# A change to a kernel

A Trainium2 kernel in Tile. Each change is traced through the code before it is run; then its result is given, and at the end why.

## The inputs

From the reference program:

~~~python
D_MODEL = 2048
BATCH = 1
SEQ = 256
DEPTH = 1
CHUNK = 64
GLA_HEADS = 4
GLA_DK = 128
GLA_DV = 256
GLA_QK = GLA_HEADS * GLA_DK
GLA_V = GLA_HEADS * GLA_DV
GLA_LORA = 16
GLA_TAU = 16.0
RWKV_HEADS = 16
RWKV_HD = 64
RWKV_W = RWKV_HEADS * RWKV_HD
DECAY_LORA = 96
AAA_LORA = 96
GATE_LORA = 256
GN_EPS = 64e-5
N_BRANCH = 2
D_FF = 5632
NORM_EPS = 1e-6
GLA_SPLITS = (GLA_QK, GLA_QK, GLA_V, GLA_V, GLA_LORA)
GLA_IN = 2 * GLA_QK + 2 * GLA_V + GLA_LORA
RWKV_SPLITS = (RWKV_W, RWKV_W, RWKV_W, DECAY_LORA, AAA_LORA, GATE_LORA)
RWKV_IN = 3 * RWKV_W + DECAY_LORA + AAA_LORA + GATE_LORA
D_IN = GLA_IN + RWKV_IN + N_BRANCH * D_MODEL
BRANCH_IN = GLA_V + RWKV_W
kernel_name = "hybrid_gla_rwkv7_macaron_block"
_first_inputs = setup_inputs
_narrow_inputs = setup_inputs
~~~

The reference program's inputs, by name, type and shape:

~~~text
x: float32 [1, 256, 2048]
ffn1_norm: float32 [1, 2048]
ffn1_wg: float32 [1, 2048, 5632]
ffn1_wu: float32 [1, 2048, 5632]
ffn1_wd: float32 [1, 5632, 2048]
mix_norm: float32 [1, 2048]
w_in: float32 [1, 2048, 10704]
gla_w_a2: float32 [1, 16, 512]
gla_b_a: float32 [1, 512]
gla_gn_w: float32 [1, 256]
rwkv_mu: float32 [1, 3520]
rwkv_w0: float32 [1, 1024]
rwkv_w_w2: float32 [1, 96, 1024]
rwkv_a0: float32 [1, 1024]
rwkv_w_a2: float32 [1, 96, 1024]
rwkv_w_g2: float32 [1, 256, 1024]
rwkv_k_k: float32 [1, 1024]
rwkv_k_a: float32 [1, 1024]
rwkv_r_k: float32 [1, 16, 64]
rwkv_lnx_w: float32 [1, 1024]
rwkv_lnx_b: float32 [1, 1024]
gate_b: float32 [1, 4096]
w_branch: float32 [1, 2048, 2048]
w_out: float32 [1, 2048, 2048]
ffn2_norm: float32 [1, 2048]
ffn2_wg: float32 [1, 2048, 5632]
ffn2_wu: float32 [1, 2048, 5632]
ffn2_wd: float32 [1, 5632, 2048]
final_norm: float32 [2048]
~~~

## The kernel

This version passes the check below.

~~~python
import math
from contextlib import ExitStack, contextmanager
import numpy as np
import concourse.bacc as bacc
import concourse.bass as bass
import concourse.tile as tile
from concourse import mybir
from concourse._compat import with_exitstack
from concourse.bass_utils import run_bass_kernel_spmd
F32 = mybir.dt.float32
F32R = mybir.dt.float32r
U8 = mybir.dt.uint8
AF = mybir.ActivationFunctionType
ALU = mybir.AluOpType
AX = mybir.AxisListType
P = 128
SEQ = 256
D = 2048
D_FF = 5632
CH = 64
NB = 512
NT = SEQ // P
EPS = 1e-6
GN_EPS = 64e-5
DECAY = math.exp(-0.5)
Q_OFF, K_OFF, V_OFF, R_OFF, A_OFF = 0, 512, 1024, 2048, 3072
RR_OFF, RK_OFF, RV_OFF, LORA_OFF, GATE_OFF = 3088, 4112, 5136, 6160, 6608
C_ID, C_ME, C_MO, C_MI, C_EYE, C_BLK, C_SCAN, C_SEL = 0, 128, 192, 256, 320, 384, 512, 1024
C_MSK = 1026
C_N = C_MSK + 12 * 64
LEVELS = (1, 2, 4, 8, 16, 32)
R_F1, R_MIX, R_F2, R_W0, R_A0, R_KK, R_KA, R_RK = 0, 16, 32, 48, 56, 64, 72, 80
R_MUR, R_MUK, R_BA, R_MUW, R_MUA, R_MUG = 88, 96, 104, 108, 109, 110
R_N = 112
def constants():
    c = np.zeros((P, C_N), np.float32)
    i = np.arange(P)
    s = i % CH
    t = np.arange(CH)
    c[:, C_ID:C_ID + P] = np.eye(P)
    strict = (s[:, None] < t[None, :]).astype(np.float32)
    low = (i < CH)[:, None]
    c[:, C_ME:C_ME + CH] = np.where(low, -strict, strict)
    c[:, C_MO:C_MO + CH] = np.where(low, strict, -strict)
    c[:, C_MI:C_MI + CH] = s[:, None] <= t[None, :]
    c[:, C_EYE:C_EYE + CH] = s[:, None] == t[None, :]
    c[:, C_BLK:C_BLK + P] = (i[:, None] // CH) == (i[None, :] // CH)
    c[:, C_SCAN:C_SCAN + 512] = (np.arange(512) % CH != 0)[None, :]
    c[:, C_SEL:C_SEL + 2] = (i[:, None] // CH) == np.arange(2)[None, :]
    for n, w in enumerate(LEVELS):
        same = (s[:, None] // (2 * w)) == (t[None, :] // (2 * w))
        row = same & ((s[:, None] // w) % 2 == 1) & ((t[None, :] // w) % 2 == 0)
        col = same & ((s[:, None] // w) % 2 == 0) & ((t[None, :] // w) % 2 == 1)
        c[:, C_MSK + 2 * n * CH:C_MSK + (2 * n + 1) * CH] = row
        c[:, C_MSK + (2 * n + 1) * CH:C_MSK + (2 * n + 2) * CH] = col
    return c
@with_exitstack
def block_kernel(ctx, tc, A, out, dbg=None):
    nc = tc.nc
    PSUM, DRAM = bass.MemoryType.PSUM, bass.MemoryType.DRAM
    const = ctx.enter_context(tc.tile_pool(name="const", bufs=1))
    actp = ctx.enter_context(tc.tile_pool(name="actp", bufs=1))
    small = ctx.enter_context(tc.tile_pool(name="small", bufs=4))
    tiny = ctx.enter_context(tc.tile_pool(name="tiny", bufs=4))
    dram = ctx.enter_context(tc.tile_pool(name="dram", bufs=1, space=DRAM))
    pmm = ctx.enter_context(tc.tile_pool(name="pmm", bufs=4, space=PSUM))
    psm = ctx.enter_context(tc.tile_pool(name="psm", bufs=4, space=PSUM))
    cnt = [0]
    def nm(s):
        cnt[0] += 1
        return f"{s}_{cnt[0]}"
    def mk(pool, shape, tag, dtype=F32, bufs=None):
        return pool.tile(shape, dtype, tag=tag, name=nm(tag), bufs=bufs)
    def h2(shape):
        return mk(small, shape, "h2")
    def tn(shape, tag, bufs=2):
        return mk(tiny, shape, tag, bufs=bufs)
    def pst(shape):
        return mk(psm, shape, "ps")
    def tap(name, ap):
        if dbg and name in dbg:
            nc.sync.dma_start(dbg[name], ap)
    @contextmanager
    def phase(name):
        with tc.tile_pool(name=name, bufs=1, reuse_waits="tile") as pool:
            yield pool
    def mm(*args, **kw):
        tc.keep_in_program_order(nc.tensor.matmul(*args, **kw))
    def tr(*args):
        tc.keep_in_program_order(nc.tensor.transpose(*args))
    now, side = [0.0], []
    def later(gen, delay=0.0):
        side.append([now[0] + delay, len(side), gen])
    def step(task):
        wait = next(task[2], None)
        if wait is None:
            side.remove(task)
        else:
            task[0] = max(task[0], now[0] - 3.0) + wait
    def tick(us):
        now[0] += us
        for task in sorted(side, key=lambda a: a[0]):
            if task[0] <= now[0]:
                step(task)
    def drain(until=None):
        while side and not (until and until()):
            step(min(side, key=lambda a: a[0]))
    cst = const.tile([P, C_MSK], F32, name="cst")
    msk = const.tile([P, 2 * len(LEVELS), CH], U8, name="msk")
    vec = const.tile([P, R_N], F32, name="vec")
    nc.sync.dma_start(cst[:, 0:P], A["c_f32"][:, 0:P])
    ident = cst[:, C_ID:C_ID + P]
    eye = cst[:, C_EYE:C_EYE + CH]
    blk = cst[:, C_BLK:C_BLK + P]
    scanm = cst[:, C_SCAN:C_SCAN + 512]
    mu = A["rwkv_mu"][0]
    def vectors():
        rows = h2([P, P])
        nc.gpsimd.memset(rows, 0.0)
        for r0, src in (
            (R_F1, A["ffn1_norm"][0]),
            (R_MIX, A["mix_norm"][0]),
            (R_F2, A["ffn2_norm"][0]),
            (R_W0, A["rwkv_w0"][0]),
            (R_A0, A["rwkv_a0"][0]),
            (R_KK, A["rwkv_k_k"][0]),
            (R_KA, A["rwkv_k_a"][0]),
            (R_RK, A["rwkv_r_k"][0].rearrange("h d -> (h d)")),
            (R_MUR, mu[0:1024]),
            (R_MUK, mu[1024:2048]),
            (R_BA, A["gla_b_a"][0]),
            (R_MUG, mu[3264:3520]),
        ):
            v = src.rearrange("(r c) -> r c", c=P)
            nc.gpsimd.dma_start(rows[r0:r0 + v.shape[0], :], v)
        nc.gpsimd.dma_start(rows[R_MUW:R_MUW + 2, 0:96], mu[3072:3264].rearrange("(r c) -> r c", c=96))
        pv = pst([P, P])
        tr(pv[:, 0:R_N], rows[0:R_N, :], ident[0:R_N, 0:R_N])
        nc.vector.tensor_copy(vec, pv[:, 0:R_N])
    def col(r, n=P):
        return vec[0:n, r:r + 1]
    wpool = {}
    def wload(parts, width):
        raw = mk(wpool["pool"], [P, 4, NB], "raw", bufs=wpool["raw"])
        for src, off, n in parts:
            nc.sync.dma_start(raw[:, :, off:off + n], src.rearrange("(k p) n -> p k n", p=P))
        res = []
        for h in range(2):
            hi = mk(wpool["pool"], [P, 2, NB], "hi", F32R, wpool["split"])
            lo = mk(wpool["pool"], [P, 2, NB], "lo", F32R, wpool["split"])
            src = raw[:, 2 * h:2 * h + 2, 0:width]
            with tc.high_priority():
                nc.scalar.copy(hi[:, :, 0:width], src)
                nc.vector.tensor_sub(lo[:, :, 0:width], src, hi.bitcast(F32)[:, :, 0:width])
            for k in range(2):
                res.append((hi[:, k, 0:width], lo[:, k, 0:width]))
        return res
    def linear(xhl, nk, wsrc, width=NB):
        ps = [mk(pmm, [P, NB], "pm") for _ in range(NT)]
        for kg in range(nk // 4):
            for j, (hi, lo) in enumerate(wload(wsrc(kg * 4 * P), width)):
                kt = 4 * kg + j
                for t in range(NT):
                    xh, xl = xhl(kt, t)
                    o = ps[t][:, 0:width]
                    mm(o, xh, hi, start=kt == 0, stop=False)
                    mm(o, xh, lo, start=False, stop=False)
                    mm(o, xl, hi, start=False, stop=kt == nk - 1)
                tick(6 * width / 2400)
        return ps
    def cols(w, c0, n=NB):
        return lambda r0: [(w[r0:r0 + 4 * P, c0:c0 + n], 0, n)]
    def rsqrt(dst, ss, scale, eps):
        v = tn(list(ss.shape), "rsv")
        h = tn(list(ss.shape), "rsh")
        nc.vector.tensor_scalar(v, ss, scale, eps, ALU.mult, ALU.add)
        nc.gpsimd.memset(h, -0.5)
        nc.gpsimd.tensor_tensor(dst, v, h, ALU.pow)
    def split(hi, lo, src):
        nc.scalar.copy(hi, src)
        nc.vector.tensor_sub(lo, src, hi.bitcast(F32))
    class Normed:
        def __init__(self, x, g0):
            self.x, self.g0, self.done = x, g0, 0
            self.part = tn([P, NT, 4], "part")
            self.rinv = tn([P, NT], "rinv")
            if g0 is not None:
                self.xh = mk(actp, [P, D // P, SEQ], "xh", F32R)
                self.xl = mk(actp, [P, D // P, SEQ], "xl", F32R)
        def stats(self, c):
            for t in range(NT):
                sq = h2([P, NB])
                nc.scalar.activation(sq, self.x[:, t, c * NB:(c + 1) * NB], AF.Square,
                                     accum_out=self.part[:, t, c:c + 1])
            if c == 3:
                ss = tn([P, NT], "ss")
                nc.vector.tensor_reduce(ss, self.part, AX.X, ALU.add)
                rsqrt(self.rinv, ss, 1.0 / D, EPS)
        def block(self, c):
            x, xh, xl = self.x, self.xh, self.xl
            for kt in range(4 * c, 4 * c + 4, 2):
                yield 1.0
                ps = pst([P, 2, SEQ])
                for j in range(2):
                    for t in range(NT):
                        tr(ps[:, j, t * P:(t + 1) * P], x[:, t, (kt + j) * P:(kt + j + 1) * P], ident)
                for j in range(2):
                    g = col(self.g0 + kt + j)
                    nc.scalar.activation(xh[:, kt + j, :], ps[:, j, :], AF.Copy, scale=g)
                    nc.vector.scalar_tensor_tensor(
                        xl[:, kt + j, :], ps[:, j, :], g, xh.bitcast(F32)[:, kt + j, :], ALU.mult, ALU.subtract)
            self.stats(c)
            self.done += 1
        def __call__(self, kt, t):
            drain(lambda: self.done > kt // 4)
            return self.xh[:, kt, t * P:(t + 1) * P], self.xl[:, kt, t * P:(t + 1) * P]
    def transposed(srcs, hi, lo):
        for t in range(NT):
            yield 2.0
            ps = pst([P, 4, P])
            for j in range(4):
                tr(ps[:, j, :], srcs[t][:, j * P:(j + 1) * P], ident)
            split(hi[:, :, t * P:(t + 1) * P], lo[:, :, t * P:(t + 1) * P], ps)
    def of(tiles):
        def get(kt, t):
            drain(lambda: len(tiles) > kt // 4)
            hi, lo = tiles[kt // 4]
            return hi[:, kt % 4, t * P:(t + 1) * P], lo[:, kt % 4, t * P:(t + 1) * P]
        return get
    def ffn(pool, x, xT, wg, wu, wd, then):
        for b0, nb in ((0, 4), (4, 4), (8, 3)):
            hid = []
            def hidden(hs):
                hi, lo = mk(pool, [P, 4, SEQ], "hid", F32R, 12), mk(pool, [P, 4, SEQ], "hid", F32R, 12)
                yield from transposed(hs, hi, lo)
                hid.append((hi, lo))
            for b in range(b0, b0 + nb):
                pg = linear(xT, 16, cols(wg, b * NB))
                pu = linear(xT, 16, cols(wu, b * NB))
                hs = []
                for t in range(NT):
                    s = h2([P, NB])
                    nc.scalar.activation(s, pg[t], AF.Silu, scale=xT.rinv[:, t:t + 1])
                    nc.vector.scalar_tensor_tensor(s, pu[t], xT.rinv[:, t:t + 1], s, ALU.mult, ALU.mult)
                    hs.append(s)
                later(hidden(hs))
            xhl = of(hid)
            for c in range(D // NB):
                pd = linear(xhl, 4 * nb, cols(wd[b0 * NB:(b0 + nb) * NB], c * NB))
                for t in range(NT):
                    xs = x[:, t, c * NB:(c + 1) * NB]
                    nc.vector.scalar_tensor_tensor(xs, pd[t], 0.5, xs, ALU.mult, ALU.add)
                if b0 == 8:
                    then(c)
    xd = dram.tile([P, NT, D], F32, name="xd")
    with phase("f1") as f1:
        wpool.update(pool=f1, raw=4, split=5)
        x = mk(f1, [P, NT, D], "x")
        for h in range(4):
            for t in range(NT):
                hs = slice(h * NB, (h + 1) * NB)
                nc.sync.dma_start(x[:, t, hs], A["x"][0, t * P:(t + 1) * P, hs])
        vectors()
        n1 = Normed(x, R_F1)
        for c in range(4):
            later(n1.block(c))
        n2 = []
        def to_mixer(c):
            if not n2:
                n2.append(Normed(x, R_MIX))
            later(n2[0].block(c), 1.5)
        ffn(f1, x, n1, A["ffn1_wg"][0], A["ffn1_wu"][0], A["ffn1_wd"][0], to_mixer)
        nc.gpsimd.dma_start(cst[:, P:C_MSK], A["c_f32"][:, P:C_MSK])
        mf = mk(f1, [P, 2 * len(LEVELS), CH], "hid", F32, 12)
        nc.gpsimd.dma_start(mf.rearrange("p a b -> p (a b)"), A["c_f32"][:, C_MSK:C_N])
        nc.vector.tensor_copy(msk, mf)
        tap("x1", x)
        nc.gpsimd.dma_start(xd, x)
        xT = n2[0]
        rinv = xT.rinv
        w_in = A["w_in"][0]
        def lora_cols(r0):
            return [(w_in[r0:r0 + 4 * P, A_OFF:A_OFF + 16], 0, 16),
                    (w_in[r0:r0 + 4 * P, LORA_OFF:LORA_OFF + 448], 16, 448)]
        lora_ps = linear(xT, 16, lora_cols, 464)
    mixer = ExitStack()
    mw = mixer.enter_context(phase("mw"))
    wpool.update(pool=mw, raw=3, split=3)
    mg = mixer.enter_context(phase("mg"))
    def ot():
        return mk(mg, [P, 4, SEQ], "ot", F32R, 6)
    def rowscaled(ps, width=NB):
        res = []
        for t in range(NT):
            s = h2([P, NB])
            nc.scalar.activation(s[:, 0:width], ps[t][:, 0:width], AF.Copy, scale=rinv[:, t:t + 1])
            res.append(s)
        return res
    def chan_major(dsts, srcs, scale=1.0):
        for t in range(NT):
            yield 2.0
            ps = pst([P, 4, P])
            for j in range(4):
                tr(ps[:, j, :], srcs[t][:, j * P:(j + 1) * P], ident)
            j = 0
            for d in dsts:
                n = d.shape[1]
                nc.scalar.mul(d[:, :, t * P:(t + 1) * P], ps[:, j:j + n, :], scale)
                j += n
    def shifted(d, p, m, n=P):
        nc.vector.tensor_sub(d[0:n, 1:SEQ], p[0:n, 0:SEQ - 1], p[0:n, 1:SEQ])
        nc.vector.tensor_scalar(d[0:n, 0:1], p[0:n, 0:1], -1.0, None, ALU.mult)
        nc.vector.scalar_tensor_tensor(p[0:n], d[0:n], m, p[0:n], ALU.mult, ALU.add)
    lora = const.tile([P, 4, SEQ], F32, name="lora")
    gla_a = tn([16, SEQ], "gla_a", 1)
    w_lo, a_lo, g_lo = lora[0:96, 0, :], lora[0:96, 1, :], lora[:, 2:4, :]
    def low_rank(tok):
        for t in range(NT):
            yield 2.0
            ps = pst([P, 4, P])
            psa = pst([P, P])
            tr(ps[0:96, 0, :], tok[t][:, 16:112], ident)
            tr(ps[0:96, 1, :], tok[t][:, 112:208], ident)
            tr(ps[:, 2, :], tok[t][:, 208:336], ident)
            tr(ps[:, 3, :], tok[t][:, 336:464], ident)
            tr(psa[0:16, :], tok[t][:, 0:16], ident)
            ts = slice(t * P, (t + 1) * P)
            nc.scalar.copy(lora[0:96, 0:2, ts], ps[0:96, 0:2, :])
            nc.scalar.copy(lora[:, 2:4, ts], ps[:, 2:4, :])
            nc.scalar.copy(gla_a[:, ts], psa[0:16, :])
        for j, (r, n) in enumerate(((R_MUW, 96), (R_MUA, 96), (R_MUG, P), (R_MUG + 1, P))):
            shifted(h2([P, SEQ]), lora[:, j, :], col(r, n), n)
        nc.scalar.activation(w_lo, w_lo, AF.Tanh)
        nc.scalar.activation(g_lo, g_lo, AF.Sigmoid)
        tap("lora", lora)
    later(low_rank(rowscaled(lora_ps, 464)))
    oglaT = []
    gpx = ExitStack()
    gp = gpx.enter_context(phase("gla"))
    def g1(shape, tag, bufs=1):
        return mk(gp, shape, tag, F32, bufs)
    gk, gq, kdec = g1([P, 4, SEQ], "gk"), g1([P, 4, SEQ], "gq"), g1([P, NT, 4, P], "kdec")
    la, mn = g1([P, 4, SEQ], "la"), g1([P, 4, SEQ], "mn")
    et, gss, gri = g1([P, 16], "et"), g1([P, 8], "gss"), g1([P, 8], "gri")
    wa2, gnw = g1([16, 512], "wa2"), g1([P, 256], "gnw")
    nc.gpsimd.dma_start(wa2, A["gla_w_a2"][0])
    nc.gpsimd.dma_start(gnw, A["gla_gn_w"][0].partition_broadcast(P))
    gv, gr, og = [], [], []
    def gla_keys(tok):
        yield from chan_major([gk], tok)
        for hp in range(2):
            yield 1.0
            ps = pst([P, 2, SEQ])
            for j in range(2):
                h = 2 * hp + j
                mm(ps[:, j, :], wa2[:, h * P:(h + 1) * P], gla_a, start=True, stop=True)
                b = col(R_BA + h)
                nc.scalar.activation(la[:, h, :], ps[:, j, :], AF.Abs, bias=b)
                nc.vector.tensor_scalar(mn[:, h, :], ps[:, j, :], b, 0.0, ALU.add, ALU.min)
        nc.scalar.activation(la, la, AF.Exp, scale=-1.0)
        nc.vector.tensor_scalar(la, la, 1.0, None, ALU.add)
        nc.scalar.activation(la, la, AF.Ln)
        nc.vector.tensor_sub(mn, mn, la)
        for hp in range(2):
            hs = slice(2 * hp, 2 * hp + 2)
            nc.vector.tensor_tensor_scan(la[:, hs, :].rearrange("p h t -> p (h t)"), scanm,
                                         mn[:, hs, :].rearrange("p h t -> p (h t)"), 0.0, ALU.mult, ALU.add)
        cum4 = la.rearrange("p h (c s) -> p (h c) s", s=CH)
        nc.scalar.activation(et, cum4[:, :, CH - 1], AF.Exp, scale=1.0 / 16)
        mn4 = mn.rearrange("p h (c s) -> p (h c) s", s=CH)
        nc.vector.tensor_sub(mn4, cum4[:, :, CH - 1:CH].to_broadcast([P, 16, CH]), cum4)
        nc.scalar.activation(mn, mn, AF.Exp, scale=1.0 / 16)
        nc.vector.tensor_mul(gk, gk, mn)
        yield 18.0
        for t in range(NT):
            ps = pst([P, 4, P])
            for h in range(4):
                tr(ps[:, h, :], gk[:, h, t * P:(t + 1) * P], ident)
            nc.scalar.copy(kdec[:, t], ps)
            yield 1.0
    def gla_out():
        og.extend(g1([P, NT, NB], "og", 2) for _ in range(2))
        state = None
        for c in range(4):
            t, r0 = c // 2, (c % 2) * CH
            new = g1([P, 4, 256], "gst", 2)
            for hp in range(2):
                yield 1.0
                ps = pst([P, 2, 256])
                for j in range(2):
                    h = 2 * hp + j
                    mm(ps[:, j, :], kdec[r0:r0 + CH, t, h, :], gv[hp][r0:r0 + CH, t, j * 256:(j + 1) * 256],
                       start=True, stop=True)
                if state is None:
                    nc.scalar.copy(new[:, 2 * hp:2 * hp + 2, :], ps)
                else:
                    for j in range(2):
                        h = 2 * hp + j
                        nc.vector.scalar_tensor_tensor(new[:, h, :], state[:, h, :], et[:, 4 * h + c:4 * h + c + 1],
                                                       ps[:, j, :], ALU.mult, ALU.add)
            state = new
            yield 1.0
            for hp in range(2):
                yield 1.0
                ps = pst([P, 2, 256])
                for j in range(2):
                    h = 2 * hp + j
                    mm(ps[r0:r0 + CH, j, :], gq[:, h, c * CH:(c + 1) * CH], state[:, h, :], start=True, stop=True)
                nc.vector.tensor_copy(og[hp][r0:r0 + CH, t, :].rearrange("p (j v) -> p j v", j=2), ps[r0:r0 + CH])
        tap("gla_o0", og[0])
        each = [(hp, t, j, 4 * hp + 2 * t + j, slice(j * 256, (j + 1) * 256))
                for hp in range(2) for t in range(NT) for j in range(2)]
        for hp, t, j, i, cs in each:
            nc.scalar.activation(h2([P, 256]), og[hp][:, t, cs], AF.Square, accum_out=gss[:, i:i + 1])
        rsqrt(gri, gss, 1.0 / 256, EPS)
        for hp, t, j, i, cs in each:
            nc.vector.scalar_tensor_tensor(og[hp][:, t, cs], og[hp][:, t, cs], gri[:, i:i + 1], gnw, ALU.mult, ALU.mult)
    def gla_gated():
        for hp in range(2):
            nc.vector.tensor_mul(og[hp], og[hp], gr[hp])
            hi, lo = ot(), ot()
            yield from transposed([og[hp][:, t, :] for t in range(NT)], hi, lo)
            oglaT.append((hi, lo))
        tap("gla_T0", oglaT[0][0].bitcast(F32))
    later(gla_keys(rowscaled(linear(xT, 16, cols(w_in, K_OFF)))))
    later(chan_major([gq], rowscaled(linear(xT, 16, cols(w_in, Q_OFF))), 128 ** -0.5))
    for res, off, func in ((gv, V_OFF, AF.Copy), (gr, R_OFF, AF.Silu)):
        for i in range(2):
            ps = linear(xT, 16, cols(w_in, off + i * NB))
            v = g1([P, NT, NB], "gvr", 4)
            for t in range(NT):
                nc.scalar.activation(v[:, t, :], ps[t], func, scale=rinv[:, t:t + 1])
            res.append(v)
        if res is gv:
            later(gla_out(), 2.0)
    drain()
    for _ in gla_gated():
        pass
    E, O = slice(0, CH), slice(CH, P)
    ROWS = (E, O)
    orwT = []
    def c4(a):
        return a.rearrange("p (c s) -> p c s", s=CH)
    def bc(a, n=4):
        return a.unsqueeze(1).to_broadcast([a.shape[0], n, a.shape[1]])
    def rt(shape, tag, bufs=2, dtype=F32):
        return mk(rw, shape, tag, dtype, bufs)
    half = []
    def rwkv_in(hh):
        rk = [rt([P, 2, SEQ], "rkr", 6) for _ in range(2)]
        later(chan_major(rk, rowscaled(linear(xT, 16, cols(w_in, RK_OFF + hh * NB)))))
        rr = [rt([P, 2, SEQ], "rkr", 6) for _ in range(2)]
        later(chan_major(rr, rowscaled(linear(xT, 16, cols(w_in, RR_OFF + hh * NB)))))
        ps = linear(xT, 16, cols(w_in, RV_OFF + hh * NB))
        rv, vp = rt([P, NT, NB], "rv"), [rt([P, NB], "vp", 2) for _ in range(NT)]
        for t in range(NT):
            nc.scalar.activation(rv[:, t, :], ps[t], AF.Copy, scale=rinv[:, t:t + 1])
        nc.vector.memset(vp[0][0:1, :], 0.0)
        for t in range(NT):
            nc.gpsimd.dma_start(vp[t][1:P, :], rv[0:P - 1, t, :])
        nc.gpsimd.dma_start(vp[1][0:1, :], rv[P - 1:P, 0, :])
        muv = rt([P, NB], "muv", 1)
        nc.gpsimd.dma_start(muv, mu[2048 + hh * NB:2048 + (hh + 1) * NB].partition_broadcast(P))
        for t in range(NT):
            nc.vector.tensor_sub(vp[t], vp[t], rv[:, t, :])
            nc.vector.tensor_mul(vp[t], vp[t], muv)
        for t in range(NT):
            nc.vector.tensor_add(rv[:, t, :], rv[:, t, :], vp[t])
        tap(f"rv{hh}", rv)
        half.append((rk, rr, rv, ot(), ot()))
    def lane(first):
        for p in range(first, 8, 2):
            while len(half) <= p // 4:
                yield 1.0
            rk, rr, rv, hi, lo = half[p // 4]
            pl = p % 4
            yield from pair(p // 4, pl, rk[pl // 2][:, pl % 2, :], rr[pl // 2][:, pl % 2, :], rv, hi, lo)
            finished.append(p)
            if all(i in finished for i in range(4 * (p // 4), 4 * (p // 4) + 4)):
                orwT.append((hi, lo))
    finished = []
    W = 1.9
    def pair(hh, pl, rk, rr, rv, hi, lo):
        p = 4 * hh + pl
        ch = slice(p * P, (p + 1) * P)
        ww, wa, wg2 = rt([96, P], "ww"), rt([96, P], "wa"), rt([P, 2, P], "wg2")
        nc.gpsimd.dma_start(ww, A["rwkv_w_w2"][0][:, ch])
        nc.gpsimd.dma_start(wa, A["rwkv_w_a2"][0][:, ch])
        nc.gpsimd.dma_start(wg2, A["rwkv_w_g2"][0][:, ch].rearrange("(k p) n -> p k n", p=P))
        lns = []
        for name in ("rwkv_lnx_w", "rwkv_lnx_b"):
            ln = rt([P, CH], name)
            v = A[name][0][ch].rearrange("(e d) -> e d", d=CH)
            for e in range(2):
                nc.gpsimd.dma_start(ln[ROWS[1 - e]], v[e, :].partition_broadcast(CH))
            lns.append(ln)
        def et_(tag):
            return rt([P, SEQ], tag, 1)
        shifted(rt([P, SEQ], "sh", 1), rk, col(R_MUK + p))
        shifted(rt([P, SEQ], "sh", 1), rr, col(R_MUR + p))
        kk, rn = et_("kk"), et_("rn")
        nc.vector.tensor_scalar(kk, rk, col(R_KK + p), None, ALU.mult)
        nc.scalar.activation(rn, kk, AF.Square)
        yield 2 * W
        ps = pst([P, 2, SEQ])
        mm(ps[:, 0, :], ww, w_lo, start=True, stop=True)
        mm(ps[:, 1, :], wa, a_lo, start=True, stop=True)
        psn = pst([P, SEQ])
        mm(psn, blk, rn, start=True, stop=True)
        pt, at, pi = et_("pt"), et_("at"), et_("pi")
        nc.scalar.activation(pt, ps[:, 0, :], AF.Sigmoid, bias=col(R_W0 + p))
        nc.scalar.activation(at, ps[:, 1, :], AF.Sigmoid, bias=col(R_A0 + p))
        nc.vector.tensor_scalar(rn, psn, 1e-24, None, ALU.max)
        nc.scalar.activation(rn, rn, AF.Sqrt)
        nc.vector.tensor_tensor_scan(pi, scanm[:, 0:SEQ], pt, 0.0, ALU.mult, ALU.add)
        nc.vector.reciprocal(rn, rn)
        nc.scalar.activation(pt, pi, AF.Exp, scale=-DECAY)
        nc.scalar.activation(pi, pi, AF.Exp, scale=DECAY)
        pc = rt([P, 4], "pc")
        nc.vector.tensor_copy(pc, c4(pt)[:, :, CH - 1])
        nc.vector.tensor_mul(kk, kk, rn)
        nc.vector.tensor_scalar(rn, at, -1.0, col(R_KA + p), ALU.add, ALU.mult)
        nc.vector.scalar_tensor_tensor(rk, rn, 1.0, rk, ALU.add, ALU.mult)
        nc.vector.tensor_mul(at, at, kk)
        nc.vector.scalar_tensor_tensor(rn, rr, col(R_RK + p), rk, ALU.mult, ALU.mult)
        tap(f"kk{p}", kk)
        tap(f"km{p}", rk)
        tap(f"pt{p}", pt)
        kr = rt([P, 4, 2, CH], "kr")
        bk = rt([P, 4, 2, CH], "bk")
        for e, r in enumerate(ROWS):
            nc.vector.tensor_mul(kr[r, :, 1 - e, :], c4(rr)[r], c4(pt)[r])
            nc.vector.tensor_mul(kr[r, :, e, 1:CH], c4(kk)[r, :, 1:CH], c4(pt)[r, :, 0:CH - 1])
            nc.vector.tensor_copy(kr[r, :, e, 0:1], c4(kk)[r, :, 0:1])
            nc.vector.tensor_mul(bk[r, :, e, :], c4(at)[r], c4(pi)[r])
            nc.vector.tensor_mul(bk[r, :, 1 - e, :], c4(rk)[r], c4(pi)[r])
        uv = rt([P, 2, 4, CH], "uv")
        for e in range(2):
            for par in range(2):
                src = rv[par * CH:(par + 1) * CH, :, pl * P + e * CH:pl * P + (e + 1) * CH]
                nc.gpsimd.dma_start(uv[ROWS[1 - e], e, :, :].rearrange("s (t r) d -> s t r d", r=2)[:, :, par, :], src)
        yield 10.0
        def quads(ps, lhs, rhs):
            for c in range(4):
                for e, r in enumerate(ROWS):
                    mm(ps[r, c, :], lhs(e, r, c), rhs(e, r, c), start=True, stop=True)
        def own(a):
            return lambda e, r, c: a[r, c, :]
        ak = rt([P, 2, 4, CH], "ak")
        lt = rt([P, 2, 4, P], "lt")
        for e, r in enumerate(ROWS):
            ps = pst([P, 4, P])
            for c in range(4):
                mm(ps[:, c, :], bk[r, c].rearrange("p a s -> p (a s)"),
                                 kr[r, c].rearrange("p a s -> p (a s)"), start=True, stop=True)
            m = (C_ME, C_MO)[e]
            ck, cr = e * CH, (1 - e) * CH
            nc.vector.tensor_mul(ak[:, e], ps[:, :, ck:ck + CH], bc(cst[:, m:m + CH]))
            nc.vector.tensor_mul(lt[:, e, :, cr:cr + CH], ps[:, :, cr:cr + CH], bc(cst[:, C_MI:C_MI + CH]))
        yield W / 2
        for e, r in enumerate(ROWS):
            ps = pst([P, 4, CH])
            for c in range(4):
                tr(ps[:, c, :], bk[r, c].rearrange("p a s -> p (a s)"), ident[r, r])
            nc.scalar.copy(lt[:, e, :, e * CH:(e + 1) * CH], ps)
        psb = pst([P, 4])
        for c in range(4):
            cs = slice(c * CH, (c + 1) * CH)
            for e, r in enumerate(ROWS):
                mm(psb[ROWS[1 - e], c:c + 1], rn[r, cs], cst[r, C_SEL + e:C_SEL + e + 1], start=True, stop=True)
        bon = rt([P, 4], "bon")
        nc.vector.tensor_copy(bon, psb)
        tap(f"bon{p}", bon)
        yield W
        wp = rt([P, 4, CH], "wp")
        ps = pst([P, 4, CH])
        quads(ps, lambda e, r, c: kr[r, c, e, :], lambda e, r, c: ident[r, r])
        nc.scalar.copy(wp, ps)
        ps = pst([P, 4, CH])
        quads(ps, lambda e, r, c: ak[ROWS[1 - e], e, c, :], lambda e, r, c: uv[ROWS[1 - e], e, c, :])
        for e, r in enumerate(ROWS):
            nc.scalar.mul(uv[r, e], ps[r], -1.0)
        xx, xt = rt([P, 4, CH], "xx"), rt([P, 4, CH], "xt")
        def lvl(n, tr, r=slice(0, P)):
            return bc(msk[r, 2 * n + tr, :])
        def nt(e, r, c):
            return ak[r, e, c, :]
        flat = "p c s -> p (c s)"
        nc.vector.tensor_copy(xt, bc(eye))
        for e, r in enumerate(ROWS):
            nc.vector.copy_predicated(xt[r], lvl(0, 1, r), ak[r, e])
        nc.vector.transpose(xx.rearrange(flat), xt.rearrange(flat))
        for n in range(1, len(LEVELS)):
            ps = pst([P, 4, CH])
            quads(ps, nt, own(xx))
            y1 = rt([P, 4, CH], "y1")
            nc.scalar.copy(y1, ps)
            yield W
            ps = pst([P, 4, CH])
            quads(ps, own(xt), own(y1))
            nc.vector.copy_predicated(xx, lvl(n, 0), ps)
            if n < len(LEVELS) - 1:
                nc.vector.transpose(xt.rearrange(flat), xx.rearrange(flat))
            yield W
        ps = pst([P, 4, P])
        quads(ps, own(xx), lambda e, r, c: lt[r, e, c, :])
        for e, r in enumerate(ROWS):
            nc.scalar.copy(lt[r, e], ps[r])
        yield W
        ps = pst([P, 4, P])
        quads(ps, own(wp), lambda e, r, c: lt[r, e, c, :])
        for e, r in enumerate(ROWS):
            nc.vector.tensor_sub(kr[r, :, e, :], bc(eye[r, :]), ps[r, :, e * CH:(e + 1) * CH])
            nc.vector.tensor_sub(kr[r, :, 1 - e, :], kr[r, :, 1 - e, :], ps[r, :, (1 - e) * CH:(2 - e) * CH])
        yl = rt([P, 4, CH], "yl")
        st = None
        for c in range(4):
            yield W
            psf = [pst([P, CH]) for _ in range(2)]
            for e, r in enumerate(ROWS):
                mm(psf[e], lt[:, e, c, :], uv[:, e, c, :], start=True, stop=c == 0)
                if c:
                    mm(psf[e], kr[r, c].rearrange("p a s -> p (a s)"), st[r, :], start=False, stop=True)
            if c < 3:
                new = rt([P, CH], "st")
                for e, r in enumerate(ROWS):
                    nc.vector.tensor_scalar(new[r], psf[e][r], pc[r, c:c + 1], None, ALU.mult)
                st = new
            for e in range(2):
                o = ROWS[1 - e]
                nc.scalar.copy(yl[o, c, :], psf[e][o])
        tap(f"y{p}", yl)
        s1, s2, rs = rt([P, 4], "s1"), rt([P, 4], "s2"), rt([P, 4], "rs")
        sq = rt([P, 4, CH], "sq", 1)
        nc.vector.tensor_reduce(s1, yl, AX.X, ALU.add)
        nc.vector.tensor_scalar(s1, s1, 1.0 / CH, None, ALU.mult)
        nc.vector.tensor_sub(yl, yl, s1.unsqueeze(2).to_broadcast([P, 4, CH]))
        nc.scalar.activation(sq, yl, AF.Square)
        nc.vector.tensor_reduce(s2, sq, AX.X, ALU.add)
        rsqrt(rs, s2, 1.0 / CH, GN_EPS)
        nc.vector.tensor_mul(yl, yl, rs.unsqueeze(2).to_broadcast([P, 4, CH]))
        nc.vector.tensor_mul(yl, yl, bc(lns[0]))
        nc.vector.tensor_add(yl, yl, bc(lns[1]))
        for e in range(2):
            o = ROWS[1 - e]
            nc.vector.tensor_mul(sq[o], uv[o, e], bon[o].unsqueeze(2).to_broadcast([CH, 4, CH]))
        nc.vector.tensor_add(yl, yl, sq)
        yield 6.0
        ps = pst([P, 2, SEQ])
        for k in range(2):
            mm(ps[:, 0, :], wg2[:, k, :], g_lo[:, k, :], start=k == 0, stop=k == 1)
        gt = rt([P, SEQ], "gt")
        nc.scalar.copy(gt, ps[:, 0, :])
        for c in range(4):
            for e, r in enumerate(ROWS):
                o = ROWS[1 - e]
                mm(ps[r, 1, c * CH:(c + 1) * CH], yl[o, c, :], ident[o, o], start=True, stop=True)
        nc.vector.tensor_mul(gt, gt, ps[:, 1, :])
        split(hi[:, pl, :], lo[:, pl, :], gt)
        tap(f"orw{p}", gt)
    gpx.close()
    rwx = ExitStack()
    rw = rwx.enter_context(phase("rw"))
    rwkv_in(0)
    later(lane(0))
    later(lane(1), 30.0)
    rwkv_in(1)
    wb = A["w_branch"][0]
    gb = A["gate_b"][0]
    md = dram.tile([4, P, NT, NB], F32, name="md")
    def gate(c0):
        ps = linear(xT, 16, cols(w_in, GATE_OFF + c0))
        b = mk(mg, [P, NB], "gb", F32, 1)
        nc.sync.dma_start(b, gb[c0:c0 + NB].partition_broadcast(P))
        s = mk(mg, [P, NT, NB], "mg", F32, 2)
        for t in range(NT):
            nc.vector.scalar_tensor_tensor(s[:, t, :], ps[t], rinv[:, t:t + 1], b, ALU.mult, ALU.add)
        nc.scalar.activation(s, s, AF.Sigmoid)
        return s
    xg, xr = of(oglaT), of(orwT)
    for j in range(4):
        s = gate(j * NB)
        ps = linear(xg, 8, cols(wb, j * NB))
        for t in range(NT):
            nc.vector.tensor_mul(s[:, t, :], s[:, t, :], ps[t])
        nc.gpsimd.dma_start(md[j], s)
    sig2 = [gate(D + j * NB) for j in range(2)]
    drain()
    rwx.close()
    mt = mixer.enter_context(phase("mt"))
    merged = []
    def merge(j):
        ps = linear(xr, 8, cols(wb[1024:2048], j * NB))
        s, m = sig2[j], mk(mt, [P, NT, NB], "mr", F32, 2)
        nc.gpsimd.dma_start(m, md[j])
        for t in range(NT):
            nc.vector.tensor_mul(s[:, t, :], s[:, t, :], ps[t])
        nc.vector.tensor_add(s, s, m)
        def split_up():
            hi, lo = mk(mt, [P, 4, SEQ], "mt", F32R, 8), mk(mt, [P, 4, SEQ], "mt", F32R, 8)
            yield from transposed([s[:, t, :] for t in range(NT)], hi, lo)
            merged.append((hi, lo))
        later(split_up(), 1.5)
    for j in range(4):
        merge(j)
        if j < 2:
            sig2.append(gate(D + (2 + j) * NB))
    xp = ctx.enter_context(tc.tile_pool(name="xp", bufs=1, side="right", reuse_waits="tile"))
    x = mk(xp, [P, NT, D], "x2")
    nc.gpsimd.dma_start(x, xd)
    xm = of(merged)
    n3 = None
    for c in range(D // NB):
        ps = linear(xm, 16, cols(A["w_out"][0], c * NB))
        for t in range(NT):
            xs = x[:, t, c * NB:(c + 1) * NB]
            nc.vector.tensor_add(xs, xs, ps[t])
        n3 = n3 or Normed(x, R_F2)
        later(n3.block(c), 1.5)
    tap("x2", x)
    mixer.close()
    with phase("f2") as f2:
        wpool.update(pool=f2, raw=4, split=5)
        n4 = Normed(x, None)
        fn = mk(f2, [P, D], "fn")
        nc.gpsimd.dma_start(fn, A["final_norm"].partition_broadcast(P))
        def final(c):
            n4.stats(c)
            for t in range(NT):
                xs = x[:, t, c * NB:(c + 1) * NB]
                nc.vector.tensor_mul(xs, xs, fn[:, c * NB:(c + 1) * NB])
        ffn(f2, x, n3, A["ffn2_wg"][0], A["ffn2_wu"][0], A["ffn2_wd"][0], final)
        for t in range(NT):
            for c in range(2):
                cs = slice(c * 1024, (c + 1) * 1024)
                r = n4.rinv[:, t:t + 1]
                if c:
                    nc.scalar.activation(x[:, t, cs], x[:, t, cs], AF.Copy, scale=r)
                else:
                    nc.vector.tensor_scalar(x[:, t, cs], x[:, t, cs], r, None, ALU.mult)
                nc.sync.dma_start(out[0, t * P:(t + 1) * P, cs], x[:, t, cs])
def kernel(**inputs):
    nc = bacc.Bacc("TRN2", target_bir_lowering=False, num_devices=1)
    arrays, args = {}, {}
    given = dict(inputs, c_f32=constants())
    for name, a in given.items():
        a = np.ascontiguousarray(a)
        arrays[f"in_{name}_dram"] = a
        args[name] = nc.dram_tensor(f"in_{name}_dram", a.shape, mybir.dt.from_np(a.dtype), kind="ExternalInput").ap()
    out = nc.dram_tensor("out_0_dram", (1, SEQ, D), F32, kind="ExternalOutput").ap()
    with tile.TileContext(nc, schedule_with_timeline_sim=True) as tc:
        block_kernel(tc, args, out)
    r = run_bass_kernel_spmd(nc, [arrays], core_ids=[0])
    return r.results[0]["out_0_dram"]
~~~

## The check

Each version is built for the chip and then run in the instruction-level simulator with its race detector on. The run must end, and the outputs must be finite and agree with the reference within bounds. A version can fail by a data race, a semaphore race, a deadlock, NaN or inf, wrong values, a read of memory that it has not written, or a refusal by the build. The simulator fills memory that was never written with NaN and refuses most reads of bytes that still belong to an earlier tile. Tile gives a tile its slot at its first write; tiles of one tag take their slots in the order in which the code first writes them, while other ready work may be reordered; a deadlock over slots is found when the kernel is built. The race detector takes semaphore waits and drains, with what follows from them, as order. Queue order serves between TensorE's matmuls and transposes, except in the row-tile case below; on another engine it does not order a compute instruction's write after an earlier compute instruction's read, whatever the distance. It also counts as data races, when nothing orders them, two engines on one PSUM bank and 32-partition quadrant, reads included; two matmuls from different row tiles of one tiling mode into one bank and quadrant; and two Pool instructions in which different Q7 cores both read or both write the same 16 partitions, the cores being counted from each operand's start partition. A wait on an engine's compute instruction covers its earlier compute instructions. Most reads of SBUF or PSUM bytes last written under another tensor's name are refused, padding included.

## Change 1, to the kernel above

~~~diff
--- before.py
+++ after.py
@@ -114,11 +114,15 @@
     blk = cst[:, C_BLK:C_BLK + P]
     scanm = cst[:, C_SCAN:C_SCAN + 512]
     mu = A["rwkv_mu"][0]
-    def vectors():
-        rows = h2([P, P])
+    vec1 = const.tile([P, 16], F32, name="vec1")
+    def first_vector(row1):
+        nc.scalar.dma_start(row1, A["ffn1_norm"][0].rearrange("(r c) -> r c", c=P))
+        pv = pst([P, 16])
+        tr(pv, row1, ident[0:16, 0:16])
+        nc.vector.tensor_copy(vec1, pv)
+    def vectors(rows):
         nc.gpsimd.memset(rows, 0.0)
         for r0, src in (
-            (R_F1, A["ffn1_norm"][0]),
             (R_MIX, A["mix_norm"][0]),
             (R_F2, A["ffn2_norm"][0]),
             (R_W0, A["rwkv_w0"][0]),
@@ -134,16 +138,21 @@
             v = src.rearrange("(r c) -> r c", c=P)
             nc.gpsimd.dma_start(rows[r0:r0 + v.shape[0], :], v)
         nc.gpsimd.dma_start(rows[R_MUW:R_MUW + 2, 0:96], mu[3072:3264].rearrange("(r c) -> r c", c=96))
+        yield 60.0
         pv = pst([P, P])
         tr(pv[:, 0:R_N], rows[0:R_N, :], ident[0:R_N, 0:R_N])
         nc.vector.tensor_copy(vec, pv[:, 0:R_N])
     def col(r, n=P):
+        if r < R_MIX:
+            return vec1[0:n, r:r + 1]
         return vec[0:n, r:r + 1]
-    wpool = {}
+    wpool, loads = {}, []
     def wload(parts, width):
         raw = mk(wpool["pool"], [P, 4, NB], "raw", bufs=wpool["raw"])
         for src, off, n in parts:
             nc.sync.dma_start(raw[:, :, off:off + n], src.rearrange("(k p) n -> p k n", p=P))
+        if loads:
+            loads.pop(0)()
         res = []
         for h in range(2):
             hi = mk(wpool["pool"], [P, 2, NB], "hi", F32R, wpool["split"])
@@ -256,14 +265,17 @@
     with phase("f1") as f1:
         wpool.update(pool=f1, raw=4, split=5)
         x = mk(f1, [P, NT, D], "x")
-        for h in range(4):
+        def xload(c):
+            cs = slice(c * NB, (c + 1) * NB)
             for t in range(NT):
-                hs = slice(h * NB, (h + 1) * NB)
-                nc.sync.dma_start(x[:, t, hs], A["x"][0, t * P:(t + 1) * P, hs])
-        vectors()
+                nc.sync.dma_start(x[:, t, cs], A["x"][0, t * P:(t + 1) * P, cs])
+        xload(0)
+        loads.extend(lambda c=c: xload(c) for c in range(1, 4))
+        first_vector(mk(f1, [16, P], "row1"))
+        later(vectors(mk(f1, [P, P], "rows")))
         n1 = Normed(x, R_F1)
         for c in range(4):
-            later(n1.block(c))
+            later(n1.block(c), 5.0 * c - 3.0)
         n2 = []
         def to_mixer(c):
             if not n2:
@@ -354,6 +366,8 @@
             for j in range(2):
                 h = 2 * hp + j
                 mm(ps[:, j, :], wa2[:, h * P:(h + 1) * P], gla_a, start=True, stop=True)
+            for j in range(2):
+                h = 2 * hp + j
                 b = col(R_BA + h)
                 nc.scalar.activation(la[:, h, :], ps[:, j, :], AF.Abs, bias=b)
                 nc.vector.tensor_scalar(mn[:, h, :], ps[:, j, :], b, 0.0, ALU.add, ALU.min)
~~~

### Trace

1. Hunks in order.
 - `vectors` now takes `rows` and becomes a generator. New `vec1` [128,16] sits in pool `const`. `first_vector` uses the scalar DMA queue, one "ps" bank and a VectorE copy. Entry `R_F1` leaves the list.
 - `yield 60.0` comes before the big transpose, and `col` sends r < 16 to `vec1`.
 - `loads` list: each `wload` pops one x chunk load after its raw DMAs.
 - Phase f1: chunk 0 of x is loaded at once and chunks 1 to 3 are deferred. New tags are "row1" [16,128] and "rows" [128,128]. Block delays become 5c - 3.
 - `gla_keys`: both matmuls into `ps` come before the ScalarE and VectorE reads.

2. `first_vector`. `A["ffn1_norm"][0]` has 2048 values, so the rearranged source is [16,128] and fills all of `row1`. `tr(pv, row1, ident[0:16, 0:16])` has input [16,128] and output [128,16], matching `pst([P, 16])`. It is fp32 in SBUF at partition 0, written to PSUM. `ident` is columns 0:128 of `cst`, loaded by the first sync DMA. The copy fills all 16 columns of `vec1`. A DMA from the ACT queue into SBUF is ordinary HWDGE use, and Tile makes the transpose wait on its semaphore.

3. Who reads `col` below 16? `self.g0 + kt + j` with g0 = 0 gives 0 to 15, all in `vec1`. R_MIX = 16 gives 16 to 31 and R_F2 gives 32 to 47, both in `vec`. `g` stays a [128,1] operand. `first_vector` is traced before any block, so `vec1` has its writer ahead of its reader.

4. First linear by hand. `side` holds vectors at 0 and blocks at -3, 2, 7, 12, with now = 0. `linear` evaluates `wload(...)` before `xhl`, so raw 0 is loaded and then `xload(1)` runs. `xhl(0,0)` drains until done > 0. The minimum is block 0 at -3. Its first step yields, giving max(-3,-3)+1 = -2. The next does kt 0 and 1 and moves to -1. The next does kt 2 and 3, runs `stats(0)`, sets done = 1 and ends. Only chunk 0 of x was read, and `xload(0)` wrote it for both t.

5. Does block 1 run before its chunk is loaded? Each tick adds 6*512/2400 = 1.28. At 1.28 vectors takes its first step (memset and DMAs) and its time becomes max(0,-1.72)+60 = 60. At 2.56 block 1 (2) yields and becomes 3. At 3.84 it transposes columns of chunk 1, and at 5.12 it finishes, so done = 2. `xload(1)` was traced in the first `wload`, which is earlier. At kt = 4 `drain` finds done > 1 already true.

6. Block 2 (7): the second `wload`, before kt = 4, issues `xload(2)`. Ticks are 6.4 and 7.68 (yield), 8.96 (first pair) and 10.24 (end, done = 3). Block 3 (12): the third `wload`, before kt = 8, issues `xload(3)`. Ticks are 11.52, 12.8 (yield), 14.08 and 15.36 (end, `stats(3)`, `rinv`). Each chunk's write is traced before its read. `lambda c=c` binds 1, 2, 3 separately. `rinv` is written inside the first linear, before the Silu that follows the second.

7. Is `vec` written before its first reader? now reaches 60 in the third linear (20.48 per linear), and the tick there runs the transpose and copy. The first `col` of 16 or more is in `n2[0].block`, launched by `to_mixer` only when `b0 == 8`, hundreds of microseconds later in this count. No drain can run that block before `vectors` has left `side`.

8. `rows` content: the memset covers 128x128. Rows 0 to 15 stay zero, as do columns 96 to 127 of rows 108 and 109, so no NaN enters the transpose. The DMAs after the memset overlap it in bytes, and Tile places the waits. `vec` columns 0:16 become zero and nobody reads them.

9. Could slots or queues cycle? Deferred x loads follow raw 0, 1 and 2, while "raw" has 4 slots. The first raw that waits for a release is the fifth, after all x loads are traced. Tag "hi" has 5 slots: two per `wload`, so the third `wload` waits for a release of the first group's tile. That needs matmuls of kt 0 and 1, which need block 0 only, traced ahead. In PE program order block 1's transposes stand after kt = 2 matmuls and before kt = 4, and of the x loads they wait only on `xload(1)`. The "ps" tiles are each emptied by copies that need no later PE work. The big transpose at 60 waits on the Pool memset and on Pool DMAs, whose sources are inputs. No cycle appears.

10. Space in f1: x 16384, raw 32768, hi and lo 40960, hid 49152, plus 1024 new, is 140288. The common pools add about 52 KB, giving about 192 KB, below about 208 KiB.

11. Space in the RWKV phase is tight, since `vec1` lives in `const`. rw: 12288+8192+4096+2048+6144+5120+16384+8192+10240+3584+320 = 76608. mw 49152. mg 24576+2048+8192 = 34816. actp 32768. small 8192. const 4128+768+448+4096 = 9440. tiny 64*5+1024 = 1344. The sum is 212320. With 64 for `vec1` it is 212384 against about 208 KiB, leaving a few hundred bytes. The Trainium skill's SBUF page gives that limit as approximate (224 less 16 KiB scratch), so a small doubt remains.

12. Reuse of `row1` and `rows` bytes after f1: the last readers are the two transposes, and Tile releases each tile after all accessors. Later pools write under new names and wholly before reading, as in the printed code. No read of the old names follows.

13. `gla_keys`. The two matmuls write columns 0:256 and 256:512 of one 2 KiB bank, both `start=True`. The second clears the bits of the first but, as the Trainium skill's PSUM page has it, not the data. Neither group accumulates further, so the values stand. `h` and `b` are recomputed in the second loop, so la and mn receive head h from `ps[:, j]`. ScalarE and VectorE both read that bank, both matmuls are traced before those reads, and Tile serialises same-bank pairs of two engines of one tensor in traced order, so no PE write falls between reads.

14. Pool neighbours: memset of `rows`, its DMAs, then later `h` memset and pow. The memsets and the pow all start at partition 0, so in them each core stays in its own 16 partitions. Chunked x writes touch columns disjoint from earlier block reads. `stats` puts each c into its own `part` column, and the reduce is traced after c = 3, in block order.

15. Weighing: no read precedes its write. The riskiest new access is block 3's read of the deferred x chunk, closed by `loads.pop(0)()` in the third `wload`. The tight RWKV space sum closes with a few hundred bytes. The forecast is a pass.

Verdict before the run: it passes the check (chance of passing: 88 in 100).

### Result

The version passed the check.

## Why change 1 passed

A near version produced NaN or inf:

~~~text
NonfiniteError: ps_18_142 has 32768 nan elements, 100%
~~~

From that version to this one:

~~~diff
--- before.py
+++ after.py
@@ -276,5 +276,5 @@
         n1 = Normed(x, R_F1)
         for c in range(4):
-            later(n1.block(c))
+            later(n1.block(c), 5.0 * c - 3.0)
         n2 = []
         def to_mixer(c):
~~~

Nothing ties a `Normed` block to its x chunk except trace order: `xload(1)`, `xload(2)` and `xload(3)` are issued by `loads.pop(0)()` in the first three `wload` calls, while `block` reads x whenever `step` picks its task. The line that keeps reads behind loads is `later(n1.block(c), 5.0 * c - 3.0)`. The first `drain` takes block 0 at -3, -2 and -1 and stops. Block 2 transposes from 8.96 and block 3 from 14.08, after the `wload` calls before kt = 4 and kt = 8.

With `later(n1.block(c))` all blocks start at 0. The first `drain` sends `vectors` to 60 and each block to 1.0. Block 0 then does its first pair and moves to 2.0, so blocks 1, 2 and 3, at 1.0, go before it can finish. Only chunks 0 and 1 have been loaded. Counting `nm` calls from x as 1, `ps_18` is block 2's first tile (not run: the count is made by hand). Its 32768 NaN elements fit one 128 by 256 read of `ps[:, j, :]`, transposed from x columns not yet written.

The deciding rule comes from the code and the stated check: Tile orders accesses as traced, so a read traced before its write does not wait for it, and here the transposes take the NaN fill from x.

On a chip. No chip run of this version is shown, and a pass in the simulator leaves that open.

The trace in hindsight. The forecast was right. Steps 4 to 6 decided it: they run the `side` times by hand and put each `xload` before the block that reads it. The near version's message confirms that this order carries the risk; there block 2 breaks first, while step 15 named block 3's read, which has the same protection. Recounted: tick 1.28, the third linear reaching 60, 140288 bytes in f1, and 212384 bytes in the RWKV phase with a few hundred left. The pass settles the doubt left in step 11 about the approximate SBUF limit, and the slot question of step 9. No step rested on left-out lines.

To carry over. When loads are deferred into callbacks and their readers are generators run by a cooperative scheduler, step the task times through the first drain, ties included, and check that every read is traced after the load of its own chunk.
